# A change to a kernel

A Trainium2 kernel in Tile. Each change is traced through the code before it is run; then its result is given, and at the end why.

## The inputs

From the reference program:

~~~python
D_MODEL = 1024
BATCH = 1
SEQ = 1024
DEPTH = 1
MEM_LEN = 256
FOX_HEAD_DIM = 64
FOX_WIDTH = D_MODEL // 2
FOX_HEADS = FOX_WIDTH // FOX_HEAD_DIM
HGRN_KDIM = 128
HGRN_VDIM = 128
HGRN_WIDTH = D_MODEL - FOX_WIDTH
HGRN_HEADS = HGRN_WIDTH // HGRN_VDIM
IN_COLS = 3 * FOX_WIDTH + FOX_HEADS + 4 * HGRN_WIDTH
XATTN_HEADS = 4
XATTN_HEAD_DIM = D_MODEL // XATTN_HEADS
D_FF = 2816
CONV_WIDTH = 3
Q_BLOCK = 128
HGRN_CHUNK = 64
LN_EPS = 1e-5
RMS_EPS = 1e-6
ALPHA = (2.0 * DEPTH) ** 0.25
BETA = (8.0 * DEPTH) ** -0.25
kernel_name = 'hymba_fox_hgrn2_convffn_deepnorm'
_drawn_inputs = setup_inputs
def setup_inputs(seed: int = 0) -> dict:
    key = jax.random.key(seed)
    ks = jax.random.split(key, 24)
    f32 = jnp.float32
    nrm = lambda k, shp, s: jax.random.normal(k, shp, f32) * s
    d_is = D_MODEL ** -0.5
    col_scale = jnp.concatenate([
        jnp.ones((2 * FOX_WIDTH,), f32), jnp.full((FOX_WIDTH,), BETA, f32),
        jnp.ones((FOX_HEADS + 2 * HGRN_WIDTH,), f32), jnp.full((HGRN_WIDTH,), BETA, f32),
        jnp.ones((HGRN_WIDTH,), f32)])
    kv_scale = jnp.concatenate([jnp.ones((D_MODEL,), f32), jnp.full((D_MODEL,), BETA, f32)])
    return {
        'x': nrm(ks[0], (BATCH, SEQ, D_MODEL), 1.0),
        'mem': nrm(ks[1], (BATCH, MEM_LEN, D_MODEL), 1.0),
        'w_in': nrm(ks[2], (DEPTH, D_MODEL, IN_COLS), d_is) * col_scale,
        'b_fox_f': jax.random.uniform(ks[3], (DEPTH, FOX_HEADS), f32, 1.0, 4.0),
        'hgrn_lb_logits': nrm(ks[4], (DEPTH + 1, HGRN_WIDTH), 0.5),
        'hgrn_norm_g': 1.0 + nrm(ks[5], (DEPTH, HGRN_WIDTH), 0.02),
        'w_out': nrm(ks[6], (DEPTH, D_MODEL, D_MODEL), d_is * BETA),
        'ln1_g': 1.0 + nrm(ks[7], (DEPTH, D_MODEL), 0.02),
        'ln1_b': nrm(ks[8], (DEPTH, D_MODEL), 0.02),
        'xa_wq': nrm(ks[9], (DEPTH, D_MODEL, D_MODEL), d_is),
        'xa_wkv': nrm(ks[10], (DEPTH, D_MODEL, 2 * D_MODEL), d_is) * kv_scale,
        'xa_wo': nrm(ks[11], (DEPTH, D_MODEL, D_MODEL), d_is * BETA),
        'ln2_g': 1.0 + nrm(ks[12], (DEPTH, D_MODEL), 0.02),
        'ln2_b': nrm(ks[13], (DEPTH, D_MODEL), 0.02),
        'ffn_w_up': nrm(ks[14], (DEPTH, D_MODEL, 2 * D_FF), d_is),
        'ffn_conv_w': nrm(ks[15], (DEPTH, CONV_WIDTH, 2 * D_FF), CONV_WIDTH ** -0.5),
        'ffn_conv_b': nrm(ks[16], (DEPTH, 2 * D_FF), 0.02),
        'ffn_w_down': nrm(ks[17], (DEPTH, D_FF, D_MODEL), D_FF ** -0.5 * BETA),
        'ln3_g': 1.0 + nrm(ks[18], (DEPTH, D_MODEL), 0.02),
        'ln3_b': nrm(ks[19], (DEPTH, D_MODEL), 0.02),
    }
def setup_inputs(seed=0):
    import zlib
    import numpy as np
    out = dict(_drawn_inputs(seed))
    spreads = {}
    factors = {'hgrn_norm_g': 21.463,
     'ln1_g': 2.74,
     'ln1_b': 2.898,
     'ln2_g': 2.772,
     'ffn_conv_b': 6.77,
     'ln3_g': 8.447,
     'ln3_b': 8.259,
     'ln2_b': 6.306}
    for name, (base, spread) in spreads.items():
        noise = np.random.default_rng([zlib.crc32(name.encode()), seed]).standard_normal(out[name].shape)
        drawn = base * np.exp(spread * noise) if base else spread * noise
        out[name] = __import__('jax').numpy.asarray(drawn.astype(out[name].dtype))
    for name, factor in factors.items():
        out[name] = (out[name] * factor).astype(out[name].dtype)
    return out
~~~

## The kernel

This version passes the check below.

~~~python
import math
from contextlib import ExitStack
from itertools import chain, islice
import concourse.bass as bass
import concourse.tile as tile
from concourse import mybir
from concourse.masks import make_identity
from concourse._compat import with_exitstack
F32 = mybir.dt.float32
F32R = mybir.dt.float32r
U8 = mybir.dt.uint8
AF = mybir.ActivationFunctionType
ALU = mybir.AluOpType
P = 128
S = 1024
D = 1024
ALPHA = 2.0 ** 0.25
LN_EPS = 1e-5
RMS_EPS = 1e-6
NEG = -1e30
D_FF = 2816
NF = D_FF // P
NSLOT = 47
FOX_RING = 10
HP = 0
WT = [1.6, 2.6, 3.6, 4.6]
WRING = 4
KV1 = 12
H0R, HR, FR, KR, XR = 1.8, 1.1, 1.25, 1.6, 1.5
PV = "t"
C_FQ, C_FK, C_FV, C_FF = 0, 512, 1024, 1536
C_HQ, C_HF, C_HI, C_HG = 1544, 2056, 2568, 3080
class Slots:
    def __init__(self, pool, n):
        self.pool = pool
        self.free_list = list(range(n))
        self.where = {}
        self.count = 0
    def get(self, shape, dtype=F32, name="t"):
        i = self.free_list.pop(0)
        self.count += 1
        t = self.pool.tile(shape, dtype, tag=f"slot{i}", name=f"{name}_{self.count}", bufs=1)
        self.where[id(t)] = (i, t)
        return t
    def reserve(self, n):
        sub = Slots(self.pool, 0)
        sub.free_list = [self.free_list.pop(0) for _ in range(n)]
        sub.count = 100000 + self.count * 100
        return sub
    def give_back(self, sub):
        assert not sub.where
        self.free_list += sub.free_list
    def put(self, *tiles):
        for t in tiles:
            i, _ = self.where.pop(id(t))
            self.free_list.append(i)
@with_exitstack
def hybrid_block(ctx: ExitStack, tc: tile.TileContext, x, mem, w_in, b_fox_f, lb_logits, norm_g, w_out,
                 ln1_g, ln1_b, xa_wq, xa_wkv, xa_wo, ln2_g, ln2_b, w_up, conv_w, conv_b, w_down,
                 ln3_g, ln3_b, out):
    nc = tc.nc
    x, mem, w_in, w_out = x[0], mem[0], w_in[0], w_out[0]
    xa_wq, xa_wkv, xa_wo = xa_wq[0], xa_wkv[0], xa_wo[0]
    w_up, conv_w, w_down, out = w_up[0], conv_w[0], w_down[0], out[0]
    const = ctx.enter_context(tc.tile_pool(name="const", bufs=1))
    rawp = ctx.enter_context(tc.tile_pool(name="rawp", bufs=3))
    slotp = ctx.enter_context(tc.tile_pool(name="slotp", bufs=1))
    small = ctx.enter_context(tc.tile_pool(name="small", bufs=4))
    psum = ctx.enter_context(tc.tile_pool(name="psum", bufs=2, space=bass.MemoryType.PSUM))
    dram = ctx.enter_context(tc.tile_pool(name="dram", bufs=1, space=bass.MemoryType.DRAM))
    slots = Slots(slotp, NSLOT)
    get, put = slots.get, slots.put
    wslots = slots.reserve(WRING)
    def bank(tag, shape=(P, 512)):
        return psum.tile(list(shape), F32, tag=tag, name=f"ps_{tag}", bufs={"pj": 1, "t": 3, "S": 2}[tag])
    nc.scalar.preload_act_table_set("natural_log_exp_and_others")
    ident = const.tile([P, P], F32, name="ident")
    make_identity(nc, ident)
    tri = const.tile([P, P], F32, name="tri")
    nc.gpsimd.memset(tri, 0.0)
    nc.gpsimd.affine_select(tri, tri, [[-1, P]], ALU.is_ge, NEG, base=0, channel_multiplier=1)
    LEVELS = [64, 32, 16, 8, 4, 2, 1]
    lmask = const.tile([P, 8, 64], U8, name="lmask")
    mtmp = const.tile([P, P], F32, name="mtmp")
    for li, m in enumerate(LEVELS):
        nb = 64 // m
        v = mtmp[:, :64].rearrange("p (b r) -> p b r", r=m)
        nc.gpsimd.memset(mtmp, 1.0)
        nc.gpsimd.affine_select(v, v, [[-2 * m, nb], [0, m]], ALU.is_ge, 0.0, base=0, channel_multiplier=1)
        nc.gpsimd.affine_select(v, v, [[2 * m, nb], [0, m]], ALU.is_ge, 0.0, base=m - 1, channel_multiplier=-1)
        nc.vector.tensor_copy(lmask[:, li, :], mtmp[:, :64])
    imask = const.tile([P, P], U8, name="imask")
    nc.vector.tensor_copy(imask, ident)
    mhalf = const.tile([P, 4], F32, name="mhalf")
    nc.gpsimd.memset(mhalf, -0.5)
    def load_rows_T(dst, parts):
        rows = get([P, P], name="prow")
        n = 0
        for ap in parts:
            nc.gpsimd.dma_start(rows[n:n + ap.shape[0], :], ap)
            n += ap.shape[0]
        ps = bank("t")
        nc.tensor.transpose(ps[:, :n], rows[:n, :], ident[:n, :n])
        nc.vector.tensor_copy(dst, ps[:, :n])
        put(rows)
    x1_dram = dram.tile([S, D], F32, name="x1_dram")
    x2_dram = dram.tile([S, D], F32, name="x2_dram")
    c_dram = dram.tile([8, S], F32, name="c_dram")
    mix_dram = [dram.tile([D, 512], F32, name=f"mix{t}") for t in range(2)]
    att_dram = [dram.tile([D, 512], F32, name=f"att{t}") for t in range(2)]
    def mm(o, l, r, start, stop):
        nc.tensor.matmul(o, l, r, start=start, stop=stop)
    def mm3(o, lh, ll, rh, rl, start, stop):
        mm(o, lh, rh, start, False)
        mm(o, lh, rl, False, False)
        mm(o, ll, rh, False, stop)
    def split(src, h, l, lo="pool"):
        nc.scalar.copy(h, src)
        eng = nc.gpsimd if lo == "pool" else nc.vector
        eng.tensor_tensor(l, src, h.bitcast(F32), ALU.subtract)
    def load_w(ap, col, lo="pool"):
        raw = rawp.tile([P, 8, P], F32, tag="raw", name="raw")
        nc.sync.dma_start(raw, ap[:, col:col + P].rearrange("(k p) c -> p k c", p=P))
        h, l = wslots.get([P, 8, P], F32R, "wh"), wslots.get([P, 8, P], F32R, "wl")
        split(raw, h, l, lo)
        return h, l
    def load_rows(ap, row, lo="pool"):
        raw = rawp.tile([P, D], F32, tag="raw", name="raw")
        nc.sync.dma_start(raw, ap[row:row + P, :])
        h, l = get([P, D], F32R, "wh"), get([P, D], F32R, "wl")
        split(raw, h, l, lo)
        return h, l
    def new_xT():
        return [[[get([P, 2, 512], F32R, "xT") for _ in range(2)] for _ in range(4)] for _ in range(2)]
    def transpose_tile(nat, st, xT):
        half, c = divmod(st, 4)
        for q in range(2):
            ps = bank("t")
            for k in range(4):
                kk = 4 * q + k
                nc.tensor.transpose(ps[:, k * P:(k + 1) * P], nat[:, kk * P:(kk + 1) * P], ident)
            for j in range(2):
                h, l = xT[half][2 * q + j]
                src = ps[:, j * 256:(j + 1) * 256].rearrange("p (k s) -> p k s", k=2)
                cs = slice(c * P, (c + 1) * P)
                nc.scalar.copy(h[:, :, cs], src)
                nc.vector.tensor_tensor(l[:, :, cs], src, h[:, :, cs].bitcast(F32), ALU.subtract)
    def xk(xT, half, k):
        h, l = xT[half][k // 2]
        return h[:, k % 2, :], l[:, k % 2, :]
    def proj_half(w, xT, half, ps):
        wh, wl = w
        for k in range(8):
            rh, rl = xk(xT, half, k)
            mm3(ps, wh[:, k, :], wl[:, k, :], rh, rl, k == 0, k == 7)
    class Stream:
        def __init__(self, todo, ahead=1, lo="pool"):
            self.todo, self.ready, self.ahead, self.lo, self.hp = list(todo), [], ahead, lo, 0
        def load(self):
            if self.todo:
                ap, col = self.todo.pop(0)
                with tc.high_priority(offset=self.hp):
                    self.ready.append((col, load_w(ap, col, self.lo)))
                self.hp = HP
        def take(self, col, ahead=None):
            ahead = self.ahead if ahead is None else ahead
            while self.todo and len(self.ready) < 1 + ahead:
                self.load()
            c, w = self.ready.pop(0)
            assert c == col
            return w
    def proj(stream, col, xT, consume, tag="pj"):
        w = stream.take(col)
        for half in range(2):
            ps = bank(tag)
            proj_half(w, xT, half, ps)
            with tc.high_priority(offset=HP):
                consume(half, ps)
            yield 5.2
        wslots.put(*w)
    def interleave(main, filler, rate):
        due = 0.0
        for weight in main:
            due += rate * weight
            while due > 0.0:
                due -= next(filler, 1e9)
        for _ in filler:
            pass
    def run(steps):
        for _ in steps:
            pass
    def hs(half):
        return slice(half * 512, (half + 1) * 512)
    win = Stream([(w_in, c + h * P) for h in range(4) for c in (C_HF, C_HQ, C_HG)]
                 + [(w_in, c + p * P) for p in range(4) for c in (C_FV, C_FQ, C_FK)])
    win.load()
    xT = new_xT()
    for st in range(8):
        xt = get([P, D], name="x")
        (nc.sync if st % 2 == 0 else nc.scalar).dma_start(xt, x[st * P:(st + 1) * P, :])
        transpose_tile(xt, st, xT)
        put(xt)
    par = const.tile([P, 12], F32, name="par")
    cw = const.tile([P, 3, 2 * NF], F32, name="cw")
    cb = const.tile([P, 2 * NF], F32, name="cb")
    bff = const.tile([8, 1], F32, name="bff")
    with nc.allow_non_contiguous_dma(reason="eight gate biases"):
        nc.gpsimd.dma_start(bff, b_fox_f.rearrange("o h -> h o"))
    load_rows_T(par, [lb_logits[0].rearrange("(h p) -> h p", p=P), lb_logits[1].rearrange("(h p) -> h p", p=P),
                      norm_g[0].rearrange("(h p) -> h p", p=P)])
    lbr = par[:, 0:8].rearrange("p (r h) -> p r h", r=2)
    gn = par[:, 8:12]
    lb = const.tile([P, 4], F32, name="lb")
    oml = const.tile([P, 4], F32, name="oml")
    lmx = const.tile([P, 4], F32, name="lmx")
    le = const.tile([P, 2, 4], F32, name="le")
    nc.vector.tensor_tensor(lmx, lbr[:, 0], lbr[:, 1], ALU.max)
    nc.vector.tensor_tensor(le[:, 0], lbr[:, 0], lmx, ALU.subtract)
    nc.vector.tensor_tensor(le[:, 1], lbr[:, 1], lmx, ALU.subtract)
    nc.scalar.activation(le, le, AF.Exp)
    nc.vector.tensor_tensor(lmx, le[:, 0], le[:, 1], ALU.add)
    nc.vector.reciprocal(lmx, lmx)
    nc.vector.tensor_tensor(lb, le[:, 0], lmx, ALU.mult)
    nc.vector.tensor_scalar(oml, lb, -1.0, 1.0, ALU.mult, ALU.add)
    nc.vector.tensor_scalar(lb, lb, 1e-19, None, ALU.max)
    def log_sig_parts(z, L):
        nc.scalar.activation(L, z, AF.Abs)
        nc.scalar.activation(L, L, AF.Exp, scale=-1.0)
        nc.scalar.activation(L, L, AF.Ln, bias=1.0)
    hv = []
    def hgrn_proj(h):
        z = get([P, S], name="z")
        yield from proj(win, C_HF + h * P, xT, lambda half, ps: nc.scalar.copy(z[:, hs(half)], ps))
        L = get([P, S], name="L")
        lf = get([P, S], name="lf")
        log_sig_parts(z, L)
        nc.vector.scalar_tensor_tensor(lf, z, 0.0, L, ALU.min, ALU.subtract)
        nc.scalar.activation(lf, lf, AF.Exp)
        nc.scalar.activation(lf, lf, AF.Ln, scale=oml[:, h:h + 1], bias=lb[:, h:h + 1])
        k = z
        nc.vector.scalar_tensor_tensor(k, z, 0.0, L, ALU.max, ALU.add)
        nc.scalar.activation(k, k, AF.Exp, scale=-1.0)
        put(L)
        cum = get([P, 8, P], name="cum")
        nc.vector.tensor_tensor_scan(cum.rearrange("p c s -> p (c s)"), creset.rearrange("p c s -> p (c s)"), lf, 0.0,
                                     ALU.mult, ALU.add)
        put(lf)
        q = get([P, S], name="q")
        yield from proj(win, C_HQ + h * P, xT,
                        lambda half, ps: nc.scalar.activation(q[:, hs(half)], ps, AF.Copy, scale=oml[:, h:h + 1]))
        G = get([P, S], name="G")
        yield from proj(win, C_HG + h * P, xT, lambda half, ps: nc.scalar.copy(G[:, hs(half)], ps))
        L = get([P, S], name="L")
        log_sig_parts(G, L)
        nc.vector.scalar_tensor_tensor(L, G, 0.0, L, ALU.min, ALU.subtract)
        nc.scalar.activation(L, L, AF.Exp)
        nc.vector.scalar_tensor_tensor(G, G, gn[:, h:h + 1], L, ALU.mult, ALU.mult)
        put(L)
        heads[h] = k, cum, q, G
    heads = {}
    def hgrn_main(h):
        k, cum, q, G = heads.pop(h)
        cumf = cum.rearrange("p c s -> p (c s)")
        qe = get([P, 8, P], name="qe")
        nc.scalar.activation(qe, cum, AF.Exp)
        nc.vector.tensor_tensor(qe, qe, q.rearrange("p (c s) -> p c s", c=8), ALU.mult)
        ST = get([P, 8, P], name="ST")
        nc.gpsimd.memset(ST, 0.0)
        for li, m in enumerate(LEVELS):
            nb = S // (2 * m)
            X = get([P, S], name="X")
            Xv = X.rearrange("p (b t m) -> p b t m", t=2, m=m)
            cv = cumf.rearrange("p (b t m) -> p b t m", t=2, m=m)
            kv_ = k.rearrange("p (b t m) -> p b t m", t=2, m=m)
            qv = q.rearrange("p (b t m) -> p b t m", t=2, m=m)
            mid = cv[:, :, 0, m - 1:m].to_broadcast([P, nb, m])
            nc.vector.tensor_tensor(Xv[:, :, 1, :], cv[:, :, 1, :], mid, ALU.subtract)
            if m > 1:
                nc.vector.tensor_tensor(Xv[:, :, 0, :], mid, cv[:, :, 0, :], ALU.subtract)
                nc.scalar.activation(X, X, AF.Exp)
                nc.vector.tensor_tensor(Xv[:, :, 0, :], Xv[:, :, 0, :], kv_[:, :, 0, :], ALU.mult)
            else:
                nc.scalar.activation(Xv[:, :, 1, :], Xv[:, :, 1, :], AF.Exp)
            nc.vector.tensor_tensor(Xv[:, :, 1, :], Xv[:, :, 1, :], qv[:, :, 1, :], ALU.mult)
            lhs = X if m > 1 else k
            ps = bank("t")
            nbc = 64 // m
            for c in range(8):
                mm(ps[:, c * 64:(c + 1) * 64].rearrange("p (b m) -> p b m", m=m), lhs[:, c * P:(c + 1) * P],
                   Xv[:, c * nbc:(c + 1) * nbc, 1, :], True, True)
            dst = ST.rearrange("p c (b t m) -> p c b t m", t=2, m=m)
            nc.vector.copy_predicated(
                dst[:, :, :, 1, :],
                lmask[:, li, :].rearrange("p (b m) -> p b m", m=m).unsqueeze(1).to_broadcast([P, 8, nbc, m]),
                ps.rearrange("p (c b m) -> p c b m", c=8, m=m))
            put(X)
            yield 3.0
        ps = bank("S", (P, 1024))
        for c in range(8):
            mm(ps[:, c * P:(c + 1) * P], k[:, c * P:(c + 1) * P], q[:, c * P:(c + 1) * P], True, True)
        nc.vector.copy_predicated(ST, imask[:, None, :].to_broadcast([P, 8, P]),
                                  ps.rearrange("p (c t) -> p c t", c=8))
        put(q)
        yield 2.0
        kd = get([P, 8, P], name="kd")
        nc.vector.tensor_tensor(kd, cum[:, :, P - 1:P].to_broadcast([P, 8, P]), cum, ALU.subtract)
        nc.scalar.activation(kd, kd, AF.Exp)
        nc.vector.tensor_tensor(kd, kd, k.rearrange("p (c s) -> p c s", c=8), ALU.mult)
        el = small.tile([P, 8], F32, tag="el", name="el", bufs=2)
        nc.scalar.activation(el, cum[:, :, P - 1], AF.Exp)
        kdT = get([P, 8, P], name="kdT")
        for b in range(2):
            ps = bank("t")
            for c in range(4):
                nc.tensor.transpose(ps[:, c * P:(c + 1) * P], kd[:, 4 * b + c, :], ident)
            nc.scalar.copy(kdT[:, 4 * b:4 * b + 4, :].rearrange("p c s -> p (c s)"), ps)
        put(kd)
        state = get([P, 8, P], name="state")
        for b in range(2):
            ps = bank("S", (P, 1024))
            for c in range(4 * b, min(4 * b + 4, 7)):
                mm(ps[:, (c % 4) * P:(c % 4 + 1) * P], kdT[:, c, :], hv[h][:, c, :], True, True)
            for c in range(4 * b, min(4 * b + 4, 7)):
                src = ps[:, (c % 4) * P:(c % 4 + 1) * P]
                if c == 0:
                    nc.vector.tensor_copy(state[:, 1, :], src)
                else:
                    nc.vector.scalar_tensor_tensor(state[:, c + 1, :], state[:, c, :], el[:, c:c + 1], src,
                                                   ALU.mult, ALU.add)
        put(kdT, k, cum)
        yield 4.0
        for b in range(2):
            ps = bank("S", (P, 1024))
            on = get([P, 2, 4, P], name="on")
            ss = small.tile([P, 4], F32, tag="ss", name="ss")
            for c in range(4):
                cc = 4 * b + c
                o = ps[:, c * P:(c + 1) * P]
                mm(o, ST[:, cc, :], hv[h][:, cc, :], True, cc == 0)
                if cc:
                    mm(o, qe[:, cc, :], state[:, cc, :], False, True)
                nc.scalar.activation(on[:, 0, c, :], o, AF.Square, accum_out=ss[:, c:c + 1])
            rs = small.tile([P, 4], F32, tag="rs", name="rs")
            nc.gpsimd.tensor_scalar(rs, ss, 1.0 / P, RMS_EPS, ALU.mult, ALU.add)
            nc.gpsimd.tensor_tensor(rs, rs, mhalf, ALU.pow)
            nc.vector.tensor_tensor(on[:, 1], ps[:, :512].rearrange("p (c v) -> p c v", c=4),
                                    rs.unsqueeze(2).to_broadcast([P, 4, P]), ALU.mult)
            pt = bank("t")
            for c in range(4):
                nc.tensor.transpose(pt[:, c * P:(c + 1) * P], on[:, 1, c, :], ident)
            om = on[:, 0].rearrange("p c s -> p (c s)")
            nc.vector.tensor_tensor(om, pt, G[:, hs(b)], ALU.mult)
            nc.sync.dma_start(mix_dram[b][(4 + h) * P:(5 + h) * P, :], om)
            put(on)
            yield 2.5
        put(ST, qe, state, G, hv[h])
    creset = get([P, 8, P], F32, name="creset")
    nc.gpsimd.memset(creset, 1.0)
    nc.gpsimd.memset(creset[:, :, 0:1], 0.0)
    def forget_gates():
        wff = rawp.tile([P, 8, 8], F32, tag="wff", name="wff", bufs=1)
        with nc.allow_non_contiguous_dma(reason="eight gate columns"):
            nc.gpsimd.dma_start(wff, w_in[:, C_FF:C_FF + 8].rearrange("(k p) c -> p k c", p=P))
        wf = get([P, 8, P], F32R, "wf")
        nc.vector.memset(wf.bitcast(F32), 0.0)
        nc.scalar.copy(wf[:, :, 0:8], wff)
        nc.vector.tensor_tensor(wf[:, :, 32:40], wff, wf[:, :, 0:8].bitcast(F32), ALU.subtract)
        ff = get([8, S], name="ff")
        fe = get([8, S], name="fe")
        for half in range(2):
            ps = bank("pj")
            for k in range(8):
                rh, rl = xk(xT, half, k)
                mm(ps, wf[:, k, :], rh, k == 0, False)
                mm(ps, wf[:, k, :], rl, False, k == 7)
            nc.scalar.copy(fe[:, hs(half)], ps[32:40, :])
            nc.vector.scalar_tensor_tensor(ff[:, hs(half)], ps[0:8, :], bff, fe[:, hs(half)], ALU.add, ALU.add)
            yield 3.5
        put(wf)
        fu = get([8, S], name="fu")
        fl = get([8, S], name="fl")
        nc.scalar.activation(fe, ff, AF.Abs)
        nc.scalar.activation(fe, fe, AF.Exp, scale=-1.0)
        nc.vector.tensor_scalar(fu, fe, 1.0, None, ALU.add)
        nc.scalar.activation(fl, fu, AF.Ln)
        nc.vector.scalar_tensor_tensor(fe, fu, -1.0, fe, ALU.add, ALU.subtract)
        nc.scalar.activation(fu, fl, AF.Exp, scale=-1.0)
        nc.vector.tensor_tensor(fe, fe, fu, ALU.mult)
        nc.vector.tensor_tensor(fl, fl, fe, ALU.subtract)
        nc.vector.scalar_tensor_tensor(fl, ff, 0.0, fl, ALU.min, ALU.subtract)
        nc.vector.memset(fe, -1.0)
        nc.vector.tensor_scalar(fl, fl, -1.0, None, ALU.mult)
        nc.vector.memset(fu, 1.0)
        nc.vector.tensor_tensor_scan(fe, fu, fl, 0.0, ALU.mult, ALU.add)
        nc.gpsimd.dma_start(c_dram, fe)
        put(ff, fe, fu, fl)
    def hgrn_values():
        hv.extend(get([P, 8, P], name="hv") for _ in range(4))
        wv = []
        for kq in range(4):
            raws = []
            for k in (2 * kq, 2 * kq + 1):
                raw = rawp.tile([P, 512], F32, tag="raw", name="raw")
                nc.sync.dma_start(raw, w_in[k * P:(k + 1) * P, C_HI:C_HI + 512])
                t = get([P, 2, 512], F32R, "wv")
                split(raw, t[:, 0], t[:, 1])
                wv.append(t)
        for st in range(8):
            half, c = divmod(st, 4)
            ps = bank("pj")
            for k in range(8):
                lh, ll = xk(xT, half, k)
                cs = slice(c * P, (c + 1) * P)
                mm3(ps, lh[:, cs], ll[:, cs], wv[k][:, 0], wv[k][:, 1], k == 0, k == 7)
            for h in range(4):
                nc.scalar.copy(hv[h][:, st, :], ps[:, h * P:(h + 1) * P])
            yield 5.2
        put(*wv)
    half_rows = [slice(0, 64), slice(64, 128)]
    def decay(head):
        t = slots.get([P, S], name="cbc")
        nc.sync.dma_start(t, c_dram[head:head + 1, :].to_broadcast([P, S]))
        return t
    def fox_proj(p):
        vT = get([P, S], name="vT")
        yield from proj(win, C_FV + p * P, xT, lambda half, ps: nc.scalar.copy(vT[:, hs(half)], ps))
        V = [get([P, 8, P], F32R, "V") for _ in range(2)]
        for b in range(2):
            ps = bank("t")
            for c in range(4):
                st = 4 * b + c
                nc.tensor.transpose(ps[:, c * P:(c + 1) * P], vT[:, st * P:(st + 1) * P], ident)
            pv = ps.rearrange("p (c e) -> p c e", c=4)
            for j in range(2):
                vh = V[j][:, 4 * b:4 * b + 4, 64 * j:64 * j + 64]
                vl = V[j][:, 4 * b:4 * b + 4, 64 - 64 * j:128 - 64 * j]
                nc.scalar.copy(vh, pv[:, :, 64 * j:64 * j + 64])
                nc.vector.tensor_tensor(vl, pv[:, :, 64 * j:64 * j + 64], vh.bitcast(F32), ALU.subtract)
        put(vT)
        Q = [get([P, S], F32R, "Q") for _ in range(2)]
        def take_q(half, ps):
            for j in range(2):
                me, ot = half_rows[j], half_rows[1 - j]
                nc.scalar.activation(Q[j][me, hs(half)], ps[me, :], AF.Copy, scale=0.125)
                nc.vector.scalar_tensor_tensor(Q[j][ot, hs(half)], ps[me, :], 0.125,
                                               Q[j][me, hs(half)].bitcast(F32), ALU.mult, ALU.subtract)
        yield from proj(win, C_FQ + p * P, xT, take_q)
        cbc = [decay(2 * p)] + ([decay(2 * p + 1)] if p == 3 else [])
        KH = [get([P, S], F32R, "KH") for _ in range(2)]
        KL = [get([P, S], F32R, "KL") for _ in range(2)]
        def take_k(half, ps):
            for j in range(2):
                me, ot = half_rows[j], half_rows[1 - j]
                cs = hs(half)
                nc.scalar.copy(KH[j][me, cs], ps[me, :])
                nc.vector.tensor_tensor(KL[j][me, cs], ps[me, :], KH[j][me, cs].bitcast(F32), ALU.subtract)
                nc.sync.dma_start(KH[j][ot, cs].bitcast(F32), KH[j][me, cs].bitcast(F32))
                nc.sync.dma_start(KL[j][ot, cs].bitcast(F32), KL[j][me, cs].bitcast(F32))
        yield from proj(win, C_FK + p * P, xT, take_k)
        pairs[p] = V, Q, KH, KL, cbc
    pairs = {}
    def fox_attend(p, by_head=True):
        V, Q, KH, KL, cbc = pairs.pop(p)
        om = slots.get([P, S], name="om")
        ring = slots.reserve(FOX_RING)
        get, put = ring.get, ring.put
        def attend(j, jq, cbc):
            me, ot = half_rows[j], half_rows[1 - j]
            pr = []
            for i in (2 * jq, 2 * jq + 1):
                n = (i + 1) * P
                ps = bank("S", (P, 1024))
                for o in range(0, n, 512):
                    w = max(256, min(512, n - o))
                    lhs = Q[j][:, i * P:(i + 1) * P]
                    mm(ps[:, o:o + w], lhs, KH[j][:, o:o + w], True, False)
                    mm(ps[:, o:o + w], lhs, KL[j][:, o:o + w], False, True)
                pt = get([P, S], name="p")
                mx = small.tile([P, 4], F32, tag="mx", name="mx")
                dg = slice(i * P, n)
                cdg = small.tile([P, P], F32, tag="cdg", name="cdg", bufs=2)
                nc.gpsimd.tensor_tensor(cdg, cbc[:, dg], tri, ALU.add)
                nc.vector.tensor_tensor_reduce(pt[:, dg], ps[:, dg], cdg, 1.0, -3e38,
                                               ALU.add, ALU.max, mx[:, 0:1])
                m = mx[:, 0:1]
                if i:
                    nc.vector.tensor_tensor_reduce(pt[:, :i * P], ps[:, :i * P], cbc[:, :i * P], 1.0, m,
                                                   ALU.add, ALU.max, mx[:, 1:2])
                    m = mx[:, 1:2]
                nc.vector.tensor_scalar(mx[:, 2:3], m, -1.0, None, ALU.mult)
                nc.scalar.activation(pt[:, :n], pt[:, :n], AF.Exp, bias=mx[:, 2:3], accum_out=mx[:, 3:4])
                rs = small.tile([P, 1], F32, tag="rs1", name="rs1")
                nc.vector.reciprocal(rs, mx[:, 3:4])
                nc.vector.tensor_scalar(pt[:, :n], pt[:, :n], rs, None, ALU.mult)
                if i % 2 == 0:
                    nc.gpsimd.memset(pt[:, n:n + P], 0.0)
                pr.append(pt)
            PT = []
            for kk in range(jq + 1):
                tp = bank("t")
                for kt in range(2):
                    for a in range(2):
                        c = 2 * kk + kt
                        nc.tensor.transpose(tp[:, (2 * kt + a) * P:(2 * kt + a + 1) * P],
                                            pr[a][:, c * P:(c + 1) * P], ident)
                t = get([P, 2, 512], F32R, "PT")
                nc.scalar.copy(t[:, 0], tp)
                nc.vector.tensor_tensor(t[:, 1], tp, t[:, 0].bitcast(F32), ALU.subtract)
                PT.append(t)
            put(*pr)
            po = bank(PV)
            for kt in range(2 * jq + 2):
                for hl in range(2):
                    mm(po[:, :256], V[j][:, kt, :], PT[kt // 2][:, hl, (kt % 2) * 256:(kt % 2) * 256 + 256],
                       kt == 0 and hl == 0, kt == 2 * jq + 1 and hl == 1)
            put(*PT)
            qs = slice(jq * 256, jq * 256 + 256)
            nc.scalar.copy(om[me, qs], po[ot, :256])
            nc.vector.tensor_tensor(om[me, qs], po[me, :256], om[me, qs], ALU.add)
        if by_head:
            for j in range(2):
                for jq in range(4):
                    attend(j, jq, cbc[j])
                    if jq == 1 and j == 0:
                        cbc.append(decay(2 * p + 1))
                    yield WT[jq]
                slots.put(cbc[j], Q[j], KH[j], KL[j], V[j])
            for t in range(2):
                nc.sync.dma_start(mix_dram[t][p * P:(p + 1) * P, :], om[:, hs(t)])
        else:
            for jq in range(4):
                for j in range(2):
                    attend(j, jq, cbc[j])
                    yield WT[jq]
                if jq % 2:
                    nc.sync.dma_start(mix_dram[jq // 2][p * P:(p + 1) * P, :], om[:, hs(jq // 2)])
            slots.put(*cbc, *Q, *KH, *KL, *V)
        slots.give_back(ring)
        slots.put(om)
    wxa = Stream([(xa_wkv, c * P) for c in range(16)] + [(xa_wq, c * P) for c in range(8)])
    KT, VM, wout, wo = [], [], [], []
    def memory_kv():
        mT = [[get([P, 4, 256], F32R, "mT") for _ in range(2)] for _ in range(2)]
        for mt, mn in enumerate(mems):
            for q in range(2):
                ps = bank("t")
                for k in range(4):
                    nc.tensor.transpose(ps[:, k * P:(k + 1) * P], mn[:, (4 * q + k) * P:(4 * q + k + 1) * P], ident)
                src = ps.rearrange("p (k s) -> p k s", k=4)
                h, l = (t[:, :, mt * P:(mt + 1) * P] for t in mT[q])
                nc.scalar.copy(h, src)
                nc.vector.tensor_tensor(l, src, h.bitcast(F32), ALU.subtract)
            put(mn)
            yield 1.0
        KT.extend([get([P, 4, 256], F32R, "KT") for _ in range(2)] for _ in range(2))
        VM.extend([get([P, 2, 512], F32R, "VM") for _ in range(2)] for _ in range(2))
        for c in range(16):
            wh, wl = wxa.take(c * P)
            ps = bank("pj")
            for k in range(8):
                mm3(ps[:, :256], wh[:, k, :], wl[:, k, :], mT[k // 4][0][:, k % 4, :], mT[k // 4][1][:, k % 4, :],
                    k == 0, k == 7)
            wslots.put(wh, wl)
            q, r = divmod(c % 8, 4)
            if c < 8:
                h, l = KT[q][0][:, r, :], KT[q][1][:, r, :]
                nc.scalar.copy(h, ps[:, :256])
                nc.vector.tensor_tensor(l, ps[:, :256], h.bitcast(F32), ALU.subtract)
            else:
                vt = small.tile([P, 256], F32, tag="vt", name="vt", bufs=2)
                nc.scalar.copy(vt, ps[:, :256])
                tp = bank("t")
                for mt in range(2):
                    nc.tensor.transpose(tp[:, mt * P:(mt + 1) * P], vt[:, mt * P:(mt + 1) * P], ident)
                src = tp[:, :256].rearrange("p (m c) -> p m c", m=2)
                h, l = (t[:, :, r * P:(r + 1) * P] for t in VM[q])
                nc.scalar.copy(h, src)
                nc.vector.tensor_tensor(l, src, h.bitcast(F32), ALU.subtract)
            yield 2.8
        put(*[t for p in mT for t in p])
    def out_rows(weight, w, n=8):
        for _ in range(n):
            w.append(load_rows(weight, len(w) * P, "dve"))
    def drop(xTh):
        for pair in xTh:
            put(*pair)
    run(hgrn_proj(0))
    interleave(hgrn_main(0), chain(forget_gates(), hgrn_values(), hgrn_proj(1)), H0R)
    for h in range(1, 4):
        interleave(hgrn_main(h), hgrn_proj(h + 1) if h < 3 else fox_proj(0), HR)
    put(creset)
    for p in range(3):
        interleave(fox_attend(p), fox_proj(p + 1), FR)
    drop(xT[0])
    drop(xT[1])
    mems = [get([P, D], name="mem") for _ in range(2)]
    for mt in range(2):
        nc.sync.dma_start(mems[mt], mem[mt * P:(mt + 1) * P, :])
    kv = memory_kv()
    interleave(fox_attend(3, by_head=False), islice(kv, KV1), KR)
    out_rows(w_out, wout)
    run(kv)
    def load_gb(g, b):
        gt, bt = get([P, D], name="g"), get([P, D], name="b")
        nc.scalar.dma_start(gt, g.to_broadcast([P, D]))
        nc.scalar.dma_start(bt, b.to_broadcast([P, D]))
        return gt, bt
    def layer_norm(y, g, b, scale="dve", add="dve"):
        st = small.tile([P, 2, 6], F32, tag="bn", name="bn")
        mv = small.tile([P, 4], F32, tag="mv", name="mv")
        for j in range(2):
            nc.vector.bn_stats(st[:, j, :], y[:, hs(j)])
        nc.vector.bn_aggr(mv[:, 0:2], st)
        nc.gpsimd.tensor_scalar(mv[:, 2:3], mv[:, 1:2], LN_EPS, None, ALU.add)
        nc.gpsimd.tensor_tensor(mv[:, 2:3], mv[:, 2:3], mhalf[:, 0:1], ALU.pow)
        if scale == "act":
            nc.vector.scalar_tensor_tensor(mv[:, 3:4], mv[:, 0:1], -1.0, mv[:, 2:3], ALU.mult, ALU.mult)
            nc.scalar.activation(y, y, AF.Identity, scale=mv[:, 2:3], bias=mv[:, 3:4])
        else:
            nc.vector.tensor_scalar(y, y, mv[:, 0:1], mv[:, 2:3], ALU.subtract, ALU.mult)
        nc.vector.tensor_tensor(y, y, g, ALU.mult)
        (nc.gpsimd if add == "pool" else nc.vector).tensor_tensor(y, y, b, ALU.add)
    def natural_proj(src, w, residual, g, b, store, xo):
        gb = load_gb(g, b)
        kept = []
        def prep(st):
            half, c = divmod(st, 4)
            h, l = get([P, 8, P], F32R, "mh"), get([P, 8, P], F32R, "ml")
            m = get([P, 8, P], name="m")
            nc.sync.dma_start(m, src[half].rearrange("(k p) s -> p k s", p=P)[:, :, c * P:(c + 1) * P])
            split(m, h, l, "dve")
            put(m)
            y = get([P, D], name="y")
            nc.sync.dma_start(y, residual[st * P:(st + 1) * P, :])
            return h, l, y
        def new_half():
            return [[get([P, 2, 512], F32R, "xT") for _ in range(2)] for _ in range(4)]
        nxt = prep(0)
        for st in range(8):
            h, l, y = nxt
            ps = bank("S", (P, 1024))
            for n in range(2):
                for k in range(8):
                    mm3(ps[:, hs(n)], h[:, k, :], l[:, k, :], w[k][0][:, hs(n)], w[k][1][:, hs(n)], k == 0, k == 7)
                nc.vector.scalar_tensor_tensor(y[:, hs(n)], y[:, hs(n)], ALPHA, ps[:, hs(n)], ALU.mult, ALU.add)
                if n == 0:
                    yield 5.2
            put(h, l)
            if st < 7:
                nxt = prep(st + 1)
            layer_norm(y, *gb)
            nc.scalar.dma_start(store[st * P:(st + 1) * P, :], y)
            kept.append((st, y))
            yield 5.2
            if st == 1:
                xo[0] = new_half()
            if st == 7:
                put(*[t for p in w for t in p])
                put(*gb)
                xo[1] = new_half()
            if st in (1, 2, 3, 7):
                for i, yt in kept:
                    transpose_tile(yt, i, xo)
                    put(yt)
                kept.clear()
    xT = [None, None]
    run(natural_proj(mix_dram, wout, x, ln1_g, ln1_b, x1_dram, xT))
    def xa_proj(h):
        qt = [[get([P, S], F32R, "q") for _ in range(2)] for _ in range(2)]
        ws = [wxa.take((2 * h + j) * P, 1 - j) for j in range(2)]
        for half in range(2):
            for j in range(2):
                ps = bank("pj")
                proj_half(ws[j], xT, half, ps)
                qh, ql = (t[:, hs(half)] for t in qt[j])
                nc.scalar.activation(qh, ps, AF.Copy, scale=1.0 / 16)
                nc.vector.scalar_tensor_tensor(ql, ps, 1.0 / 16, qh.bitcast(F32), ALU.mult, ALU.subtract)
                qts[h] = qt
                if half:
                    wslots.put(*ws[j])
                yield 5.2
    qts = {}
    def xa_attend(h, quarters=range(4)):
        qt = qts[h]
        for jq in quarters:
            ps = bank("S", (P, 1024))
            lg = ps[:, :512].rearrange("p (a m) -> p a m", a=2)
            for a in range(2):
                qs = slice((2 * jq + a) * P, (2 * jq + a + 1) * P)
                for j in range(2):
                    c = 2 * h + j
                    mm3(lg[:, a, :], qt[j][0][:, qs], qt[j][1][:, qs], KT[c // 4][0][:, c % 4, :],
                        KT[c // 4][1][:, c % 4, :], j == 0, j == 1)
            mx = small.tile([P, 8], F32, tag="mx2", name="mx2")
            nc.vector.tensor_reduce(mx[:, 0:2], lg, mybir.AxisListType.X, ALU.max)
            nc.vector.tensor_scalar(mx[:, 2:4], mx[:, 0:2], -1.0, None, ALU.mult)
            pt = get([P, 2, 256], name="p")
            for a in range(2):
                nc.scalar.activation(pt[:, a, :], lg[:, a, :], AF.Exp, bias=mx[:, 2 + a:3 + a],
                                     accum_out=mx[:, 4 + a:5 + a])
            nc.vector.reciprocal(mx[:, 6:8], mx[:, 4:6])
            for a in range(2):
                nc.vector.tensor_scalar(pt[:, a, :], pt[:, a, :], mx[:, 6 + a:7 + a], None, ALU.mult)
            tp = bank("t")
            for mt in range(2):
                for a in range(2):
                    nc.tensor.transpose(tp[:, (2 * mt + a) * P:(2 * mt + a + 1) * P],
                                        pt[:, a, mt * P:(mt + 1) * P], ident)
            put(pt)
            t = get([P, 2, 512], F32R, "PT")
            nc.scalar.copy(t[:, 0], tp)
            nc.vector.tensor_tensor(t[:, 1], tp, t[:, 0].bitcast(F32), ALU.subtract)
            po = bank(PV)
            for j in range(2):
                c = 2 * h + j
                cs = slice((c % 4) * P, (c % 4 + 1) * P)
                for mt in range(2):
                    ms = slice(mt * 256, mt * 256 + 256)
                    mm3(po[:, j * 256:(j + 1) * 256], VM[c // 4][0][:, mt, cs], VM[c // 4][1][:, mt, cs],
                        t[:, 0, ms], t[:, 1, ms], mt == 0, mt == 1)
            put(t)
            qs = slice((2 * jq % 4) * P, (2 * jq % 4) * P + 256)
            if jq % 2 == 0:
                om = get([P, 2, 512], name="om")
            nc.scalar.copy(om[:, :, qs], po.rearrange("p (j q) -> p j q", j=2))
            if jq % 2:
                nc.sync.dma_start(att_dram[jq // 2][2 * h * P:(2 * h + 2) * P, :].rearrange("(j p) s -> p j s", p=P), om)
                put(om)
            yield 3.6
        if jq == 3:
            put(*[t for p in qt for t in p])
    run(xa_proj(0))
    interleave(xa_attend(0), xa_proj(1), XR)
    rest = xa_proj(3)
    interleave(xa_attend(1), chain(xa_proj(2), islice(rest, 2)), XR)
    drop(xT[0])
    out_rows(xa_wo, wo, 4)
    interleave(chain(xa_attend(2, (0, 1)), xa_attend(3, (0, 1))), rest, 0.75)
    drop(xT[1])
    out_rows(xa_wo, wo, 4)
    xT2 = [None, None]
    ln2 = natural_proj(att_dram, wo, x1_dram, ln2_g, ln2_b, x2_dram, xT2)
    interleave(chain(xa_attend(2, (2, 3)), xa_attend(3, (2, 3))), islice(ln2, 4), 1.0)
    for t in KT + VM:
        put(*t)
    run(ln2)
    xT = xT2
    rw = lambda ap: ap.rearrange("(c p) -> c p", p=P)
    load_rows_T(cw[:, 0:2, :].rearrange("p j c -> p (j c)"), [rw(conv_w[0]), rw(conv_w[1])])
    load_rows_T(cw[:, 2, :], [rw(conv_w[2])])
    load_rows_T(cb, [rw(conv_b[0])])
    acc = [get([P, D], name="acc") for _ in range(8)]
    def up_chunk(col, f):
        w = wup.take(col)
        ps = bank("S", (P, 1024))
        for half in range(2):
            proj_half(w, xT, half, ps[:, hs(half)])
        wslots.put(*w)
        y = get([P, S], name="u")
        nc.scalar.activation(y, ps, AF.Identity, scale=cw[:, 2, f:f + 1], bias=cb[:, f:f + 1])
        nc.vector.scalar_tensor_tensor(y[:, 1:], ps[:, :S - 1], cw[:, 1, f:f + 1], y[:, 1:], ALU.mult, ALU.add)
        nc.vector.scalar_tensor_tensor(y[:, 2:], ps[:, :S - 2], cw[:, 0, f:f + 1], y[:, 2:], ALU.mult, ALU.add)
        return y
    wup = Stream([(w_up, j * D_FF + f * P) for f in range(NF) for j in range(2)])
    sizes = [2] * 9 + [4]
    for gi, G in enumerate(sizes):
        g0 = sum(sizes[:gi])
        hid, wd = [], []
        for f in range(g0, g0 + G):
            ya = up_chunk(f * P, f)
            yg = up_chunk(D_FF + f * P, NF + f)
            nc.scalar.activation(yg, yg, AF.Silu)
            nc.vector.tensor_tensor(ya, ya, yg, ALU.mult)
            put(yg)
            h, l = get([P, S], F32R, "hh"), get([P, S], F32R, "hl")
            split(ya, h, l, "dve")
            put(ya)
            hid.append((h, l))
            wd.append(load_rows(w_down, f * P))
        last = gi == len(sizes) - 1
        if last:
            put(*[t for a in xT for b in a for t in b])
            gb = load_gb(ln3_g, ln3_b)
        for st in range(8):
            ss = slice(st * P, (st + 1) * P)
            a_ = acc[st]
            if g0 == 0:
                xr = get([P, D], name="xr")
                nc.sync.dma_start(xr, x2_dram[ss, :])
            for n, tag in ((0, "pj" if st % 2 else "t"), (1, "t")):
                ps = bank(tag)
                for i in range(G):
                    mm3(ps, hid[i][0][:, ss], hid[i][1][:, ss], wd[i][0][:, hs(n)], wd[i][1][:, hs(n)],
                        i == 0, i == G - 1)
                if g0 == 0:
                    nc.vector.scalar_tensor_tensor(a_[:, hs(n)], xr[:, hs(n)], ALPHA, ps, ALU.mult, ALU.add)
                else:
                    nc.vector.tensor_tensor(a_[:, hs(n)], a_[:, hs(n)], ps, ALU.add)
            if g0 == 0:
                put(xr)
            if last:
                layer_norm(a_, *gb, scale="act", add="pool" if st < 6 else "dve")
                nc.sync.dma_start(out[ss, :], a_)
        put(*[t for p in hid + wd for t in p])
_INS = ['x', 'mem', 'w_in', 'b_fox_f', 'hgrn_lb_logits', 'hgrn_norm_g', 'w_out', 'ln1_g', 'ln1_b',
        'xa_wq', 'xa_wkv', 'xa_wo', 'ln2_g', 'ln2_b', 'ffn_w_up', 'ffn_conv_w', 'ffn_conv_b',
        'ffn_w_down', 'ln3_g', 'ln3_b']
_OUTS = [((1, 1024, 1024), 'float32')]
def kernel(**inputs):
    import numpy as _np
    import concourse.bacc as _bacc
    import concourse.tile as _tile
    from concourse import mybir as _mybir
    from concourse.bass_utils import run_bass_kernel_spmd as _run
    nc = _bacc.Bacc("TRN2", target_bir_lowering=False, num_devices=1)
    arrays, args = {}, []
    for name in _INS:
        a = _np.ascontiguousarray(inputs[name])
        arrays[f"in_{name}_dram"] = a
        args.append(nc.dram_tensor(f"in_{name}_dram", a.shape, _mybir.dt.from_np(a.dtype), kind="ExternalInput").ap())
    for i, (shape, dtype) in enumerate(_OUTS):
        dt = _mybir.dt.from_np(_np.dtype(dtype))
        args.append(nc.dram_tensor(f"out_{i}_dram", shape, dt, kind="ExternalOutput").ap())
    with _tile.TileContext(nc, schedule_with_timeline_sim=True) as tc:
        hybrid_block(tc, *args)
    r = _run(nc, [arrays], core_ids=[0])
    return r.results[0]["out_0_dram"]
~~~

## The check

Each version is built for the chip and then run in the instruction-level simulator with its race detector on. The run must end, and the outputs must be finite and agree with the reference within bounds. A version can fail by a data race, a semaphore race, a deadlock, NaN or inf, wrong values, a read of memory that it has not written, or a refusal by the build. The simulator fills memory that was never written with NaN and refuses most reads of bytes that still belong to an earlier tile. Tile gives a tile its slot at its first write; tiles of one tag take their slots in the order in which the code first writes them, while other ready work may be reordered; a deadlock over slots is found when the kernel is built.

## Change 1, to the kernel above

~~~diff
--- before.py
+++ after.py
@@ -26,7 +26,7 @@
 WT = [1.6, 2.6, 3.6, 4.6]
 WRING = 4
 KV1 = 12
-H0R, HR, FR, KR, XR = 1.8, 1.1, 1.25, 1.6, 1.5
+H0R, HR, FR, KR, XR = 1.5, 1.1, 1.25, 1.6, 1.5
 PV = "t"
 C_FQ, C_FK, C_FV, C_FF = 0, 512, 1024, 1536
 C_HQ, C_HF, C_HI, C_HG = 1544, 2056, 2568, 3080
~~~

### Trace

1. The single hunk changes `H0R` from 1.8 to 1.5; `HR`, `FR`, `KR` and `XR` keep their values. `H0R` is read once, in `interleave(hgrn_main(0), chain(forget_gates(), hgrn_values(), hgrn_proj(1)), H0R)`. It touches the order in which instructions of the main generator and of the filler are written, and through that the slots handed out and the `hv`, `wv`, `ff`, `fe` tiles. Shapes, tags and operands stay the same.

2. The two weight lists. `hgrn_main(0)` yields 3.0 for each of the 7 entries of `LEVELS`, then 2.0, 4.0, 2.5, 2.5. The filler yields 3.5 twice in `forget_gates`, then 5.2 after each of the 8 trips `st` of `hgrn_values`, then 5.2 per half in `hgrn_proj(1)`. `interleave` adds `rate * weight` to `due` and pulls the filler while `due > 0.0`.

3. First trips by hand at 1.5. After level 0, `due` is 4.5: two gate steps bring it to 1.0 and then -2.5. After level 1 it is 2.0: the tail of `forget_gates` runs, `hv` is allocated, and st 0 is written, leaving -3.2. Level 2: 1.3, st 1, -3.9. Level 3: 0.6, st 2, -4.6. Level 4: -0.1, no step. Level 5: 4.4, st 3, -0.8. Level 6: 3.7, st 4, -1.5. After the 2.0 yield: 1.5, st 5, -3.7. The filler then stands after st 5, with 7.0 + 6 * 5.2 = 38.2 pulled against 34.5 due.

4. Question: what does the main generator read next from `hv`? It resumes after `yield 2.0` and runs up to `yield 4.0`. That part holds `mm(ps[:, (c % 4) * P:(c % 4 + 1) * P], kdT[:, c, :], hv[h][:, c, :], True, True)` with `for c in range(4 * b, min(4 * b + 4, 7))`. For b = 0 c is 0 to 3, and for b = 1 c is 4, 5, 6. So chunk 6 of `hv[0]` is read.

5. Who writes chunk 6? Only `nc.scalar.copy(hv[h][:, st, :], ps[:, h * P:(h + 1) * P])` at st = 6. At 1.5 that line is traced only after the `yield 4.0`, when `due` becomes 2.3. At 1.8 the sum before the read is 41.4, which needs 7 + 5.2 * 7 = 43.4, so st 6 was already written: the old rate covered the need with no trip to spare. At 1.5 one trip is missing.

6. Could the scheduler move the write ahead? Tile derives dependences from access order: the read of `hv[0][:, 6, :]` precedes the copy, so the copy is a write after a read and must wait for it. No schedule supplies the chunk. The tile has its slot by then, from its write at st 0, so the read is of an allocated tile with an unwritten part.

7. What lies in those bytes? Ring slots 0 to 3 are reserved; `xT` takes 4 to 19; the eight `x` tiles use 20 to 27; `prow` takes 28, `creset` 29. `hgrn_proj(0)` uses 30 to 36, `qe` 37, `ST` 38, the level 0 `X` 39, `wf`, `ff`, `fe` 40 to 42, the level 1 `X` 43, `fu` and `fl` 44 and 45. `free_list` is FIFO, so the first `hv` takes slot 46, the last fresh slot. Nothing has written it before, so chunk 6 is never-written memory, filled with NaN, and the matmul with `kdT[:, 6, :]` consumes it into `state[:, 7, :]`.

8. Remaining reads of `hv[0]`. The b = 0 output block reads chunks 0 to 3, written. After the 4.0 yield st 6 runs, leaving -2.9; after the first 2.5 yield `due` is 0.85 and st 7 runs. The b = 1 block reads chunks 4 to 7, all written, yet it also reads the spoiled `state[:, 7, :]`.

9. Slots and weights. The `due` of the filler only lags, so fewer filler tiles are live at once during levels and `free_list` does not run short on this account. `win.take` keeps its sequence because the order inside the filler is unchanged, and `for _ in filler` drains the rest. Closed.

10. Weighing: one fault, certain on every schedule. The state matmul for c = 6 should meet bytes of `hv[0]` that no instruction has written. NaN in the state and then the output would be its consequence, so the unwritten read is ranked first and NaN second as the form in which it may be reported.

Verdict before the run: it reads memory that it has not written, or goes out of bounds (chance of passing: 3 in 100).

### Result

The version read memory that it had not written, or went out of bounds.

~~~text
RuntimeError: Attempt to read data for sbuf tensor hv_43_629 (id: 75) accessed memory that's uninitialized
~~~

## Trying a fix

Step 5 found this fault. `hv_43` is the first `hv` tile, since step 7 counts 42 `get` calls before it; 629 and id 75 name no chunk. A repair has to trace st 6 before the state matmuls at `H0R` 1.5, leaving the other heads' interleaving alone.

~~~diff
--- before.py
+++ after.py
@@ -302,5 +302,5 @@
                                   ps.rearrange("p (c t) -> p c t", c=8))
         put(q)
-        yield 2.0
+        yield 2.0 if h else 5.0
         kd = get([P, 8, P], name="kd")
         nc.vector.tensor_tensor(kd, cum[:, :, P - 1:P].to_broadcast([P, 8, P]), cum, ALU.subtract)
~~~

For head 0 the due before the state matmuls becomes 1.5 * 26 = 39.0, above the 38.2 pulled through st 5, so st 6 is traced there. After `yield 4.0` it is 45.0 against 43.4, so st 7 precedes both output blocks. With eight `wv` tiles live, `kd` and `kdT` bring the count to 41 of 43 slots, so none runs out. Heads 1 to 3 keep their weights. A wrong slot count is the small remaining risk. Chance of passing: 95 in 100.

The patched version passed the check.

The run confirms the cure: the copy for st 6 now precedes the read, and no second fault showed. The chip stays untested. `H0R` stays 1.5 and the levels keep their pace. The patch adds 4.5 of credit, giving up part of the slowing.

The forecast's "41 of 43 slots" is wrong: with `kd` and `kdT` live the count is 36 of 43. In the cause, "before the state matmuls" is more than needed, as only c = 6 reads chunk 6.

## Why change 1 failed

Nothing ties the `hv` writer to its reader except the pacing of `interleave`: Tile takes the dependence from the traced order. The check states the rule on unwritten memory. At 1.8 a credit of 41.4 against 38.2 put st 6 before the read; no assertion guarded that margin. A chip (not run) would be harmed: `state[:, 7, :]` would be built from whatever the slot held.

The trace in hindsight. Steps 3 to 5 decided it, and their sums recount correctly, as does slot 46 in step 7.

Step 9 gives a false reason: "fewer filler tiles are live at once during levels". At both rates `hgrn_values` starts after level 1, so 4 `hv` and 8 `wv` are held equally through the later levels. In the last output block the failing version holds more: the 8 `wv` are still out, while 1.8 has returned them. Space still suffices: up to the end of `hgrn_main(0)` the peak is 40 of 47 slots, the four in `wslots` included.

The patched version returns the 8 `wv` before that block too. By then its credit is 1.5 × 32.5 = 48.75 against 48.6 pulled, so the first half of `hgrn_proj(1)` is also traced there.

The result settles the doubt of step 10: the unwritten read was reported, not NaN.

Step 1 says that the tags stay the same, which is not so for tiles from `get`: their tag is `slot{i}`, and the order of the `get` calls shifts. At 1.8 the `z` of `hgrn_proj(1)` is taken before the second `on`, in the failing version after it. Step 1 also lists `ff` and `fe` as touched, yet both gate steps follow level 0 and the tail of `forget_gates` follows level 1 at either rate. Nothing in the verdict rests on these points.

To carry over. When a change alters the rate or weights that interleave two generators, recount which producer trips are traced before each consumer read of a shared tile, because Tile takes its dependences from that order.
